# A change to a kernel

A Trainium2 kernel in raw Bass. Each change is traced through the code before it is run; then its result is given, and at the end why.

## The inputs

From the reference program:

~~~python
D_MODEL = 1024
BATCH = 1
SEQ = 512
DEPTH = 1
ATTN_HEADS = 8
HEAD_DIM = 64
ATTN_WIDTH = ATTN_HEADS * HEAD_DIM
CONV_GROUPS = 8
CONV_CH = D_MODEL - ATTN_WIDTH
MIX_WIDTH = ATTN_WIDTH + CONV_CH
IN_COLS = 3 * ATTN_WIDTH + 2 * CONV_CH
CONV_KERNEL = 31
MOBA_BLOCK = 256
MOBA_TOPK = 3
Q_CHUNK = 128
NUM_BUCKETS = 32
MAX_DISTANCE = 128
D_FF = -(-8 * D_MODEL // (3 * 256)) * 256
RMS_EPS = 1e-6
LN_EPS = 1e-5
NEG_INF = -1e30
ATTN_SCALE = HEAD_DIM ** -0.5
DEPTH_2 = 2
ROT_DIM = HEAD_DIM // 4
ROPE_THETA = 500000.0
Q_BLOCK = 128
EPS = 1e-6
FOX_HEADS = D_MODEL // (2 * HEAD_DIM)
FOX_WIDTH = FOX_HEADS * HEAD_DIM
FOX_FGATE_BIAS = 3.0
DIFF_V_DIM = 2 * HEAD_DIM
DIFF_HEADS = D_MODEL // (2 * DIFF_V_DIM)
DIFF_WIDTH = DIFF_HEADS * DIFF_V_DIM
DSA_HEADS = D_MODEL // (2 * HEAD_DIM)
DSA_NOPE = HEAD_DIM - ROT_DIM
DSA_WIDTH = DSA_HEADS * HEAD_DIM
DSA_KV_RANK = 128
IDX_HEADS = 4
IDX_DIM = 64
IDX_TOPK_MAX = 256
SB_HEADS = D_MODEL // (2 * HEAD_DIM)
D_FF_2 = 2816
def setup_inputs(seed=0):
    out = dict(first_inputs(seed))
    for name, value in second_inputs(seed + 1).items():
        if name != "x":
            out[name + "_2"] = value
    return out
def setup_inputs(seed=0):
    import zlib
    import numpy as np
    out = dict(_drawn_inputs(seed))
    spreads = {}
    factors = {'mix_norm_g': 3.44,
     'conv_ln_g': 2.782,
     'ffn_norm_g': 3.068,
     'ffn_norm_2': 2.965,
     'final_norm_2': 8.077,
     'ev_fgate_b_2': 26.624,
     'ev_subln_2': 4.281,
     'od_kv_norm_2': 8.0,
     'ffn_conv_b_2': 2.908}
    for name, (base, spread) in spreads.items():
        noise = np.random.default_rng([zlib.crc32(name.encode()), seed]).standard_normal(out[name].shape)
        drawn = base * np.exp(spread * noise) if base else spread * noise
        out[name] = __import__('jax').numpy.asarray(drawn.astype(out[name].dtype))
    for name, factor in factors.items():
        out[name] = (out[name] * factor).astype(out[name].dtype)
    return out
~~~

## The kernel

This version passes the check below. Parts that the changes do not touch are left out, as marked.

~~~python
# ... lines 1 to 4 stand in the diff
from concourse import mybir
F32 = mybir.dt.float32
F32R = mybir.dt.float32r
BF16 = mybir.dt.bfloat16
I32 = mybir.dt.int32
ALU = mybir.AluOpType
ACT = mybir.ActivationFunctionType
AX = mybir.AxisListType
P = 128
S = 512
D = 1024
DC = D // P
HD = 64
HEADS = 8
FF = 2816
FC = FF // P
# ... lines 21 to 24 left out
IDXH = 4
TOPK = min(256, S // 4)
DIFFH = 4
SCALE = HD ** -0.5
# ... lines 29 to 31 left out
LN_EPS = 1e-5
LAM_INIT = 0.8 - 0.6 * math.exp(-0.3 * 0)
MAGIC = 12582912.0
# ... lines 35 to 41 stand in the diff
    BASE[_name], PAIR[_name] = _n, _o
    _n += _k
    _o += 4 if _name.startswith("down") else _k
NSLAB = _n
# ... lines 46 to 69 left out
QKV = {"in1": 0, "in2": 6, "in3": 19}
# ... lines 71 to 100 left out
UNITS = plan_units()
AHEAD = 3
def filler_steps():
    plan, step = {}, 0
    for i in range(-AHEAD, 24):
        count = 2 if i < 21 or i == 23 else 3
        plan[i] = [(6 + (step + k) // 8, (step + k) % 8) for k in range(count)]
        step += count
# ... lines 109 to 115 stand in the diff
LATER = {26: 0, 27: 1, 28: 2, 30: 3}
def runs_of(t):
    return [UNITS[t][i:i + 16] for i in range(0, len(UNITS[t]), 16)]
SEMS = (
    "consts", "add0", "pos_in", "bias_in", "rows_out", "bias_out", "fg_out", "nc_in",
    "whi", "wlo", "slab",
    "sq", "sums", "root", "rstd", "u",
    "ahi", "alo", "x",
    "gains", "sq3", "acc", "acc2", "acc3", "afree", "r23_act", "r23_dve", "rtok_mm", "rtok", "evg", "ev",
    "lin", "fconv", "fstep", "silu", "h", "hhi", "hlo",
    "pad", "glu_g", "glu", "taps", "ln_sum", "ln_act", "ln_dve", "brow_mm", "brow_ev", "masks",
# ... lines 127 to 133 stand in the diff
)
def build(nc, weights, vectors, x_in, positions, bias_rows, buckets, uk, uv,
          squares, ramp, out):
    ctx = ExitStack()
    decay_dram = nc.dram_tensor("decay_rows_scratch", (HEADS, S), F32, kind="Internal").ap()
    rows_dram = nc.dram_tensor("bias_rows_scratch", (HEADS, 640), F32, kind="Internal").ap()
    with ctx:
        def sb(name, shape, dt=F32):
            return ctx.enter_context(nc.sbuf_tensor(name, shape, dt))
# ... lines 143 to 146 left out
        raw = sb("raw", [P, 2, 2048])
        w_hi = sb("w_hi", [P, 2, 2048], F32R)
        w_lo = sb("w_lo", [P, 2, 2048], F32R)
        tmp = sb("tmp", [P, 6, S])
# ... lines 151 to 163 left out
        def area(*wanted):
            with ExitStack() as here:
                return [here.enter_context(nc.sbuf_tensor(n, s, d)) for n, s, d in wanted]
# ... lines 167 to 177 left out
        ring3, pT3, qk3, v3, ckv, v4, wuk, wuv, iwq, score, selm, max8 = area(
            *[(n + "3", s, d) for n, s, d in common],
            ("qk3", [P, 16, S], F32), ("v3", [P, QT, 512], F32), ("ckv", [P, S], F32),
            ("v4", [P, QT, 512], F32), ("wuk", [RANK, 4, P], F32), ("wuv", [P, 512], F32), ("iwq", [P, QT, IDXH], F32),
# ... lines 182 to 184 left out
        RING = {1: ring1, 2: ring2, 3: ring3}
        PT = {1: pT1, 2: pT2, 3: pT3}
        QK = {1: qk1, 2: qk2, 3: qk3}
# ... lines 188 to 195 stand in the diff
        def lane_rows(lane):
            return slice(HD * lane, HD * lane + HD)
        def lane_ring(u, lane):
            return RING[u.t][:, (2 * u.n + lane) % 8, 0:u.w]
        def lane_scores(u, lane):
            pair = 0 if shared(u) else u.n % 2
            return ps[:, 2 * pair + lane, 0:u.w]
# ... lines 203 to 211 left out
        sem = {name: ctx.enter_context(nc.semaphore("s_" + name)) for name in SEMS}
        landed = [ctx.enter_context(nc.semaphore(f"s_landed{j}")) for j in range(2)]
# ... lines 214 to 219 left out
        def _(sp):
            sp.dma_start(vec[:, :], vectors).then_inc(sem["consts"], 16)
            sp.dma_start(sq_f[:, :, :], squares[:, :, :]).then_inc(sem["consts"], 16)
            for c in range(0, DC, 2):
                sp.dma_start(xT[:, c, :], x_in[c]).then_inc(s_x[c], 16)
            for n in range(2):
                sp.dma_start(raw[:, n, :], weights[n]).then_inc(landed[n], 16)
            with sp.Fori(0, NSLAB // 2 - 1) as i:
# ... lines 228 to 233 stand in the diff
            sp.wait_ge(s_out, 16 * DC)
        @block.gpsimd
        def _(pool):
            def wait(name, value):
                pool.wait_ge(sem[name], value)
# ... lines 239 to 249 left out
            def add_squares(k):
                for c in range(1, DC):
                    wait("sq", DC * NORM[k] + c + 1)
# ... lines 253 to 257 left out
            for c in range(1, 6):
                for squares_in, first, total, name in (("sq", 0, 3, "acc2"), ("sq3", 2, 5, "acc3")):
# ... lines 260 to 263 left out
                    nc.gpsimd.tensor_tensor(tmp[:, total, :], tmp[:, first if c == 1 else total, :],
                                            tmp[:, first + step * (c % 2), :], ALU.add).then_inc(sem[name], 1)
# ... lines 266 to 268 left out
            for h in range(HEADS):
                row = bass.AP(tensor=decay_dram.tensor, offset=h * S, ap=[[0, P], [1, S]])
                pool.dma_start(ncb[:, h, :], row).then_inc(sem["nc_in"], 16)
            wait("nc_in", 16 * HEADS)
            wait("cq_ev", 1)
            for u in runs_of(2)[1]:
# ... lines 275 to 283 left out
                nc.gpsimd.tensor_tensor(own, own, tri_b.unsqueeze(1).to_broadcast([P, 2, P]), ALU.add
                                        ).then_inc(sem["dec"], 1)
            add_squares(4)
            add_squares(5)
# ... lines 288 to 294 stand in the diff
        @block.tensor
        def _(pe):
            def wait(name, value):
                pe.wait_ge(sem[name], value)
            def slab_waits(n, o):
                wait("wlo", n + 1)
# ... lines 301 to 327 left out
            def project(name, j, fill=None, halves=(0, 1), tokens=False):
                n, o = BASE[name] + j, PAIR[name] + j
                slab_waits(n, o)
                bank = 2 * (o % 2)
                if tokens:
                    last = token_major(n % 2, bank)
                else:
                    last = feature_major(n % 2, bank, a_hi, a_lo, 0, DC, True, True, fill, halves)
                last.then_inc(sem["slab"], 1)
# ... lines 337 to 363 left out
                    last.then_inc(sem["slab"], 1)
# ... lines 365 to 379 left out
                        pe.wait_ge(sem["wlo"], i * 2 + (n + 1))
                        pe.wait_ge(sem[free], i * 2 + (value + j))
                        feature_major(n % 2, 2 * (o % 2), a_hi, a_lo, 0, DC, True, True
                                      ).then_inc(sem["slab"], 1)
# ... lines 384 to 387 left out
            def ffn_down(name, f, k):
                for p in range(4):
                    k0 = 0
                    for t, nk in enumerate(DOWN_K):
                        n = BASE[name] + 3 * p + t
                        o = PAIR[name] + p
                        wait("wlo", n + 1)
                        if t == 0:
                            wait(*BANK_FREE[o - 2])
                        fill = (lambda c: wait("hlo", FC * f + c + 1)) if p == 0 else None
                        feature_major(n % 2, 2 * (o % 2), h_hi, h_lo, k0, nk, t == 0, t == 2,
                                      fill).then_inc(sem["slab"], 1)
# ... lines 400 to 406 left out
            def scores(u):
# ... lines 408 to 410 left out
                elif u.n >= 2:
                    wait("taken", 2 * (u.n - 1))
                if u.kind == "diff" and u.first:
                    wait("rope", 5 + u.p)
                if u.kind == "fox" and u.first and u.p % 2 == 0:
                    wait("qkv", QKV["in2"] + (9 if u.p == 0 else 12))
                if u.t == 2 and u.n == ALONE:
                    wait("qkv", QKV["in2"] + 13)
# ... lines 419 to 429 stand in the diff
                        qq, kk = qk3[f, 4 + u.p, q], qk3[f, KEYS[u.p], 0:u.w]
                    else:
                        c = 8 if u.kind in ("diff", "sb") else 0
                        qq, kk = QK[u.t][f, c + u.p, q], QK[u.t][f, c + 4 + u.p, 0:u.w]
                    m = pe.matmul(lane_scores(u, lane), qq, kk, start=True, stop=u.kind != "sb")
                    if u.kind != "sb":
                        m.then_inc(sem["sc"], 1)
                if u.kind == "sb":
                    for lane in range(2):
                        pe.matmul(lane_scores(u, lane)[:, u.w - P:u.w], ident_b[:, :], causal[:, 385:513],
                                  start=False, stop=True).then_inc(sem["sc"], 1)
# ... lines 441 to 452 left out
            def values(u):
# ... lines 454 to 456 left out
                if u.t == 2 and u.first and u.p % 2 == 0:
                    j = {"diff": (6, 7), "fox": (10, 13)}[u.kind][u.p // 2]
                    wait("qkv", QKV["in2"] + j)
# ... lines 460 to 462 left out
                if u.kind == "sb" and u.m == 0:
                    wait("dv", 5)
                    wait("k_ev", 4)
# ... lines 466 to 480 left out
            def expand_values(t):
                if t == 0:
                    pe.wait_ge(sem["l3_in"], 32)
                    wait("kv_dve", 2)
                    wait("lg_relu", 12)
                if t >= 2:
                    wait("v_ev", t - 1)
                pe.matmul(ps[:, 6 + t % 2, :], ckv[:, t * P:(t + 1) * P], wuv[:, :], start=True, stop=True
                          ).then_inc(sem["v_mm"], 1)
            def expand_keys(p):
                if p < 2:
                    wait("v_ev", p + 3)
                else:
                    wait("k_ev", p - 1)
                pe.matmul(ps[:, 6 + p % 2, :], wuk[:, p, :], ckv[:, :], start=True, stop=True
                          ).then_inc(sem["k_mm"], 1)
            def filler(name, j, step):
# ... lines 498 to 504 stand in the diff
                    t, dst = step // 2, ps[:, 2 + step // 4, (step // 2 % 2) * 256:(step // 2 % 2) * 256 + 256]
                    for k in range(step % 2 * 4, step % 2 * 4 + 4):
                        c = k * 256
# ... lines 508 to 511 left out
                if step == 7:
                    last.then_inc(sem["slab"], 1)
            def attend(run, steps={}):
                n, kind = len(run), run[0].kind
                for i in range(-AHEAD, n + 4):
                    if i + AHEAD < n:
                        scores(run[i + AHEAD])
                    for j, step in steps.get(i, ()):
                        filler(f"in{run[0].t}", j, step)
                    if 0 <= i < n:
                        turn(run[i])
                    if 1 <= i <= n:
                        values(run[i - 1])
                    if 0 <= i - 3 < n and run[i - 3].last and run[i - 3].kind == "diff":
                        h = run[i - 3].p
                        wait("df_sq", h + 1)
                        if i < n and run[i].kind != "diff":
                            wait("pt", 2 * run[i].n + 2)
                        if h:
                            wait("df_ln", h)
                        pe.matmul(ps[:, BT + 1, :], ones, tmp[:, 0, :], start=True, stop=True
                                  ).then_inc(sem["df_sum"], 1)
# ... lines 534 to 588 left out
            def latent():
                wait("kv_sq", 1)
                wait("rtok", 2)
                pe.matmul(ps[:, 6, :], ones, tmp[:, 2, :], start=True, stop=True).then_inc(sem["kv_sum"], 1)
            def index_logits(b):
                for h in range(IDXH):
                    g = (QT - 1 - b) * IDXH + h
                    if g >= IDXH:
                        wait("lg_relu", g - IDXH + 1)
                    elif h == IDXH - 1:
                        wait("kv_root", 1)
                    f = slice(HD * (h % 2), HD * (h % 2) + HD)
                    pe.matmul(ps[:, LOGIT_BANK[h], 0:P * (b + 1)], qk3[f, 2 + h // 2, b * P:(b + 1) * P],
                              qk3[f, 1, 0:P * (b + 1)], start=True, stop=True).then_inc(sem["lg_mm"], 1)
            project("in3", 0, in_fill("norm5"))
            late_sum(5)
            project("in3", 1)
            wait("rstd", ROOT[5])
            token_rows(tmp[:, 5, :])
            wait("qkv", QKV["in3"] + 1)
# ... lines 609 to 634 stand in the diff
            out_proj("out3", "att3")
            ffn_up("up3", "norm6", 6)
            ffn_down("down3", 2, 7)
        @block.scalar
        def _(act):
            A = nc.scalar
            def wait(name, value):
                act.wait_ge(sem[name], value)
            def split(n):
                if n >= NSLAB:
                    return
                act.wait_ge(landed[n % 2], 16 * (n // 2 + 1))
                if n >= 2:
                    wait("slab", n - 1)
                A.copy(w_hi[:, n % 2, :], raw[:, n % 2, :]).then_inc(sem["whi"], 1)
            def squares_of(k, c):
# ... lines 651 to 660 left out
                A.activation(tmp[:, c % 2, :], xT[:, c, :], ACT.Square).then_inc(sem["sq"], 1)
# ... lines 662 to 707 left out
                A.activation(tmp[:, c % 2, :], xT[:, c, :], ACT.Square).then_inc(sem["sq"], 1)
# ... lines 709 to 739 left out
                        act.wait_ge(sem["slab"], i * 2 + (n + 1))
# ... lines 741 to 746 left out
            def ffn_conv(name, f):
                cols = COL["ffn2" if f == 1 else "ffn3"]
                with act.Fori(0, FC // 2) as i:
                    act.preload_act_table_set("silu_and_others")
                    for j in range(2):
                        n, before = BASE[name] + j, FC * (f - 1) + j
                        act.wait_ge(sem["slab"], i * 2 + (n + 1))
                        act.wait_ge(landed[n % 2], i * 16 + 16 * ((n + 2) // 2 + 1))
                        A.copy(w_hi[:, n % 2, :], raw[:, n % 2, :]).then_inc(sem["whi"], 1)
                        for g in (1, 0):
                            if g:
                                act.wait_ge(sem["evg"], i * 2 + (FC * f + j + 1))
                                act.wait_ge(sem["hlo"], i * 2 + (FC * f + j - 1))
                            else:
                                act.wait_ge(sem["ev"], i * 2 + (FC * f + j + 1))
                                act.wait_ge(sem["h"], i * 2 + (FC * f + j))
# ... lines 763 to 768 left out
                        act.wait_ge(sem["h"], i * 2 + (FC * f + j + 1))
                        A.copy(h_hi[:, i * 2 + j, :], tmp[:, 3 + j, :]).then_inc(sem["hhi"], 1)
            def exps(u):
                for lane in range(2):
                    slot = (2 * u.n + lane) % 8
                    wait("taken", 2 * u.n + lane + 1)
                    e = lane_ring(u, lane)
                    A.activation(e, e, ACT.Exp, bias=stat[:, slot, 0:1], scale=-1.0,
                                 accum_out=stat[:, slot, 1:2]).then_inc(sem["ex"], 1)
            def sticks(u):
                if u.n >= 4:
                    wait("tr", 2 * (u.n - 4) + 2)
                for lane in range(2):
                    wait("sc", 2 * u.n + lane + 1)
                    A.activation(lane_ring(u, lane), lane_scores(u, lane), ACT.Sigmoid, scale=-1.0
                                 ).then_inc(sem["taken"], 1)
            def move(u):
                if u.n >= 2:
                    wait("pv", u.n - 1)
                if u.kind == "sb" and u.m == 0:
                    wait("dv", 5)
                for lane in lanes_of(u):
                    diff = u.kind == "diff"
# ... lines 792 to 802 stand in the diff
                                      ).then_inc(sem["rot_odd" if pair % 2 else "rot_even"], 16)
            def out_chunk(u):
                return (4 if u.kind in ("diff", "sb") else 0) + u.p
            def attend(run, filled={}, spare=lambda i: None):
                n, kind = len(run), run[0].kind
                ends = {i: u for i, u in enumerate(run) if u.last}
                for i in range(-AHEAD, n + 6):
# ... lines 810 to 829 left out
                    if u is not None:
                        if u.kind == "fox" and u.p == 0:
                            wait("slab", BASE["in2"] + 13)
# ... lines 833 to 865 left out
            for j in range(10):
# ... lines 867 to 876 left out
                if j >= 4:
                    wait("slab", n + 1)
                    bank = ps[:, 2 * (o % 2):2 * (o % 2) + 2, :]
                    if j < 8:
                        A.activation(qk1[:, 2 * (j - 4):2 * (j - 4) + 2, :], bank, ACT.Copy,
                                     scale=SCALE if j < 6 else 1.0).then_inc(sem["qkv"], 1)
                    else:
                        A.copy(v1[:, :, 256 * (j - 8):256 * (j - 7)], bank.rearrange(
                            "p b (t c) -> p (b t) c", c=256)).then_inc(sem["qkv"], 1)
            act.preload_act_table_set("natural_log_exp_and_others")
            attend(runs_of(1)[0], spare=lambda i: split(BASE["out1"] + 1) if i == -1 else None)
            for c in range(4):
                wait("ln_dve", c + 1)
                A.activation(tmp[:, c, :], cacc[:, c, :], ACT.Square).then_inc(sem["ln_act"], 1)
# ... lines 891 to 907 left out
            for j in range(6):
                split(BASE["in2"] + j + 2)
                if j == 0:
# ... lines 911 to 915 left out
                    A.activation(fg[:, 1, :], fg[:, 1, :], ACT.Ln, bias=vec[0:HEADS, COL["one"]:COL["one"] + 1]
                                 ).then_inc(sem["fg_act"], 1)
                    wait("partners", 1)
# ... lines 919 to 956 stand in the diff
                        elif h == IDXH - 1:
# ... lines 958 to 967 stand in the diff
            out_phase("down3", 7)
            root(7)
        @block.vector
        def _(dve):
            Vv = nc.vector
            def wait(name, value):
                dve.wait_ge(sem[name], value)
            def split(n):
                if n >= NSLAB:
                    return
                wait("whi", n + 1)
                Vv.tensor_tensor(w_lo[:, n % 2, :], raw[:, n % 2, :], w_hi[:, n % 2, :].bitcast(F32),
                                 ALU.subtract).then_inc(sem["wlo"], 1)
# ... lines 981 to 984 left out
            def normed(k, name):
                split(0)
                wait("rstd", ROOT[k])
                for c in range(DC + 1):
                    if c < DC:
                        if c >= 2:
                            wait("alo", LOWS[name] + c - 1)
                        Vv.scalar_tensor_tensor(out=tmp[:, 2 + c % 2, :], in0=xT[:, c, :],
                                                scalar=col("gain", DC * k + c), in1=tmp[:, 5, :],
                                                op0=ALU.mult, op1=ALU.mult).then_inc(sem["u"], 1)
# ... lines 995 to 1002 left out
            def out_phase(name):
                per = 3 if name.startswith("down") else 1
                for p in range(4):
                    for t in range(per):
                        n = BASE[name] + per * p + t
                        if t == per - 1:
                            wait("slab", n + 1)
                            bank = 2 * ((PAIR[name] + p) % 2)
# ... lines 1011 to 1063 left out
                        dve.wait_ge(sem["slab"], i * 2 + (n + 1))
# ... lines 1065 to 1067 left out
                                         ALU.subtract).then_inc(sem["wlo"], 1)
# ... lines 1069 to 1080 left out
            def ffn_conv(name, f):
                cols = COL["ffn2" if f == 1 else "ffn3"]
                with dve.Fori(0, FC // 2) as i:
                    for j in range(2):
                        n, o = BASE[name] + j, PAIR[name] + j
                        before = FC * (f - 1) + j
                        dve.wait_ge(sem["slab"], i * 2 + (n + 1))
# ... lines 1088 to 1092 left out
                                         ALU.subtract).then_inc(sem["wlo"], 1)
                        for tap in (1, 0):
                            for g in (1, 0):
# ... lines 1096 to 1101 left out
                                to = tmp[:, 3 + j if g else 2, lag:S]
# ... lines 1103 to 1112 left out
            for lo, hi, n in ((0, 1, 5), (0, 2, 11), (0, 3, 11), (0, 4, 4 * TAPS - 27)):
                for _ in range(n):
                    done = [sum(c == d for d, _ in tap_order) for c in range(4)]
# ... lines 1116 to 1118 left out
            def taps(count):
                for _ in range(count):
# ... lines 1121 to 1125 left out
                    if j == 0:
                        wait("glu", c + 1)
                        Vv.tensor_scalar(cacc[:, c, :], src, col("conv_w", c * TAPS), col("conv_b", c),
                                         ALU.mult, ALU.add).then_inc(sem["taps"], 1)
# ... lines 1130 to 1136 left out
            def move_features(name, j, dst, scale, halves=2, pair=None):
                n, o = BASE[name] + j, PAIR[name] + j
                wait("slab", n + 1)
                bank = 2 * (o % 2 if pair is None else pair)
                rows = (r23[:, :] if name == "in2" else tmp[:, 5, :]).unsqueeze(1).to_broadcast([P, halves, S])
                Vv.scalar_tensor_tensor(out=dst, in0=ps[:, bank:bank + halves, :], scalar=scale, in1=rows,
                                        op0=ALU.mult, op1=ALU.mult).then_inc(sem["qkv"], 1)
            def move_tokens(name, j, v, c0, pair=None):
                n, o = BASE[name] + j, PAIR[name] + j
                wait("slab", n + 1)
                bank = 2 * (o % 2 if pair is None else pair)
# ... lines 1148 to 1157 stand in the diff
                wait("rope_t", r + 1)
                wait("rope_c", r + 1)
                Vv.tensor_tensor(x, x, sc, ALU.add).then_inc(sem["rope"], 1)
            def taken(u):
                if u.n >= 4:
                    wait("tr", 2 * (u.n - 4) + 2)
                if u.kind == "diff" and u.m == 3:
                    wait("rope", 8)
                for lane in range(2):
                    h = 2 * u.p + lane
                    slot = (2 * u.n + lane) % 8
                    dst, src = lane_ring(u, lane), lane_scores(u, lane)
                    wait("sc", 2 * u.n + lane + 1)
# ... lines 1171 to 1180 left out
                    Vv.tensor_tensor_reduce(out=dst, in0=src, in1=mask, scale=-1.0, scalar=3e38, op0=ALU.add,
                                            op1=ALU.min, accum_out=stat[:, slot, 0:1]).then_inc(sem["taken"], 1)
            def sb_left(u):
                for lane in range(2):
                    wait("taken", 2 * u.n + lane + 1)
                    back = lane_ring(u, lane)[:, ::-1]
                    Vv.tensor_tensor_scan(back, back, back, 1.0, ALU.mult, ALU.bypass).then_inc(sem["pr"], 1)
# ... lines 1188 to 1210 left out
            def attend(run, spare=lambda i: None, filled={}):
                n, kind = len(run), run[0].kind
                ends = {i: u for i, u in enumerate(run) if u.last}
                name = f"att{run[0].t}"
                for i in range(-AHEAD, n + 6):
                    a = i + AHEAD
                    if a < n and run[a].kind != "sb":
                        if run[a] is runs_of(3)[1][0]:
                            latent_masks()
                        taken(run[a])
                    if 0 <= a - 1 < n:
                        if run[a - 1].kind == "sb":
                            sb_left(run[a - 1])
                        else:
                            factors(run[a - 1])
                    spare(i)
                    if i - 1 in filled:
                        split(BASE["in2"] + filled[i - 1] + 2)
                    if i in filled:
                        filled_slab(filled[i])
                    u = evicted(run, i)
                    if u is not None:
                        fills[name] += 1
                        c = (4 if u.kind == "sb" else 0) + u.p
                        wait("ahi", FILL[name] + fills[name])
                        Vv.tensor_tensor(a_lo[:, c, :], ps[:, BO + u.group % 2, :],
                                         a_hi[:, c, :].bitcast(F32), ALU.subtract).then_inc(sem["oev"], 1)
                    if i - 5 in ends and ends[i - 5].kind == "diff":
                        u = ends[i - 5]
                        wait("df_root", u.p + 1)
                        Vv.scalar_tensor_tensor(out=qk2[:, 8 + u.p, :], in0=ps[:, BO + u.group % 2, :],
                                                scalar=small[:, 6:7], in1=tmp[:, 0, :], op0=ALU.mult,
                                                op1=ALU.mult).then_inc(sem["oev"], 1)
                    if filled and i in LATER:
                        u = ends[4 * LATER[i] + 3]
                        fills[name] += 1
                        low(4 + u.p, qk2[:, 8 + u.p, :], FILL[name] + fills[name])
# ... lines 1248 to 1338 left out
            Vv.memset(ring2[:, 6:8, :], 0.0).then_inc(sem["partners"], 1)
            for j in range(6):
                n, o = BASE["in2"] + j, PAIR["in2"] + j
                if j == 0:
                    wait("slab", n + 1)
                    wait("r23_dve", 2)
                    Vv.tensor_tensor(fg[:, 0, :], ps[0:HEADS, 2 * (o % 2), :], r23[0:HEADS, :], ALU.mult
                                     ).then_inc(sem["qkv"], 1)
                    wait("qkv", QKV["in2"] + 1)
# ... lines 1348 to 1356 left out
                for c in range(2 * j - 2, 2 * j) if 1 <= j < 5 else ():
                    Vv.scalar_tensor_tensor(out=xT[:, c, :], in0=xT[:, c, :], scalar=col("gain", DC * 2 + c),
                                            in1=tmp[:, 0, :], op0=ALU.mult, op1=ALU.mult).then_inc(sem["x"], 1)
# ... lines 1360 to 1362 left out
                if j == 1:
# ... lines 1364 to 1366 left out
                    Vv.tensor_tensor_scan(fg[:, 1, :], fg[:, 2, :], fg[:, 2, :], 0.0, ALU.add, ALU.bypass
                                          ).then_inc(sem["fg_dve"], 1)
                    wait("fg_dve", 3)
# ... lines 1370 to 1382 stand in the diff
            wait("rstd", ROOT[5])
            Vv.memset(ring3[:, 0:4, :], 0.0).then_inc(sem["partners"], 1)
            rounds = sorted((r + (0, 3, 6)[2 - b], 2 - b, b, r) for b in range(3) for r in range(TOPK // 8))
            rounds = [(b, r) for _, _, b, r in rounds]
            done_top, last_of = [0], {}
            def top_rounds(count):
                def replace(k):
                    b, r = rounds[k]
                    wait("top8", k + 1)
                    Vv.match_replace(score[:, b, 0:P * (b + 2)], max8[:, b, :], score[:, b, 0:P * (b + 2)],
                                     TAKEN).then_inc(sem["topr"], 1)
                    last_of[b] = k + 1
                first, end = done_top[0], min(done_top[0] + count, len(rounds))
                for k in range(first, end):
                    b, r = rounds[k]
                    same = k > first and rounds[k - 1][0] == b
                    if same:
                        replace(k - 1)
                    if b in last_of:
                        wait("topr", last_of[b])
                    Vv.max(max8[:, b, :], score[:, b, 0:P * (b + 2)]).then_inc(sem["top8"], 1)
                    if k > first and not same:
                        replace(k - 1)
                if end > first:
                    replace(end - 1)
                done_top[0] = end
            def index_scores():
                wait("iw_tr", 1)
                Vv.tensor_scalar(iwq[:, :, :], ps[:, 7, :].rearrange("p (t f) -> p t f", f=P)[:, :, 32:36],
                                 IDXH ** -0.5, None, ALU.mult).then_inc(sem["iw_ev"], 1)
# ... lines 1413 to 1415 left out
            def add_heads(b):
                for h in range(IDXH):
                    g = (QT - 1 - b) * IDXH + h
                    wait("lg_relu", g + 1)
                    wait("score", 3 + g)
                    dst = score[:, b - 1, 0:P * (b + 1)]
                    Vv.scalar_tensor_tensor(out=dst, in0=tmp[:, LOGIT_TILE[h], 0:P * (b + 1)],
                                            scalar=iwq[:, b, h:h + 1], in1=dst, op0=ALU.mult,
                                            op1=ALU.add).then_inc(sem["score"], 1)
# ... lines 1425 to 1491 stand in the diff
                    split(BASE["out3"] + 1)
                if 0 <= i < 16:
                    top_rounds(2 if i in (2, 3) else 1)
            def latent_masks():
                top_rounds(len(rounds))
# ... lines 1497 to 1499 left out
                for b in range(3):
                    Vv.tensor_scalar(selm[:, b + 1, 0:P * (b + 2)], score[:, b, 0:P * (b + 2)], TAKEN / 2, NEG,
                                     ALU.is_gt, ALU.mult).then_inc(sem["selm"], 1)
# ... lines 1503 to 1515 left out
    return np.stack([np.ones((P, P)), np.eye(P)], axis=1).astype(np.float32)
# ... lines 1517 to 1524 left out
def pack_weights(w_in, w_out, w_gate, w_up, w_down, ev_in, ev_out, od_in, od_out, ffn_in, ffn_out):
    r = lambda a, n: np.arange(a, a + n)
    none = lambda n: np.full(n, -1)
# ... lines 1528 to 1539 left out
    both = np.concatenate([w_gate, w_up], axis=1)
    halves = [np.concatenate([r(P * j, P), r(FF + P * j, P)]) for j in range(FC)]
    res += slabs(both, halves)
# ... lines 1543 to 1545 left out
                 + [r(256 * j, 256) for j in (0, 2, 4, 1, 3, 5)])
    res += slabs(ev_out, every)
    res += slabs(ffn_in[0], halves)
# ... lines 1549 to 1556 stand in the diff
    return np.stack(res).reshape(len(res), P, 2048)
def pack_vectors(gains, conv_w, conv_b, ln_g, ln_b, ffn_w, ffn_b, subln, kv_norm, fgate_b, lams):
    v = np.zeros((P, NCOL), np.float32)
    def put(name, a):
        v[:a.shape[0], COL[name]:COL[name] + a.shape[1]] = a
    put("gain", np.concatenate([g.reshape(DC, P).T for g in gains], axis=1))
    put("conv_w", conv_w.T.reshape(4, P, TAPS).transpose(1, 0, 2).reshape(P, 4 * TAPS))
    for name, a in (("conv_b", conv_b), ("ln_g", ln_g), ("ln_b", ln_b)):
        put(name, a.reshape(4, P).T)
    for layer, name in enumerate(("ffn2", "ffn3")):
        both = np.concatenate([ffn_w[layer], ffn_b[layer][None]], axis=0)
        put(name, both.reshape(4, 2, FC, P).transpose(3, 2, 1, 0).reshape(P, FC * 8))
    put("subln", subln.reshape(P, 1))
    put("kv_norm", kv_norm.reshape(P, 1))
    put("fgate_b", fgate_b.reshape(HEADS, 1))
    put("lam", np.stack(lams, axis=1))
# ... lines 1573 to 1579 stand in the diff
    return v
def kernel(**inputs):
    import concourse.bacc as bacc
    from concourse.bass_utils import run_bass_kernel_spmd
    a = {k: np.asarray(v) for k, v in inputs.items()}
    nc = bacc.Bacc("TRN2", target_bir_lowering=False, num_devices=1)
    bias_rows = np.concatenate([a["rel_bias"], np.full((1, HEADS), NEG, np.float32)], axis=0)
# ... lines 1587 to 1615 left out
~~~

## The check

Each version is built for the chip and then run in the instruction-level simulator with its race detector on. The run must end, and the outputs must be finite and agree with the reference within bounds. A version can fail by a data race, a semaphore race, a deadlock, NaN or inf, wrong values, a read of memory that it has not written, or a refusal by the build. The simulator fills memory that was never written with NaN and refuses most reads of bytes that still belong to an earlier tile.

## Change 1, to the kernel above

~~~diff
--- before.py
+++ after.py
@@ -1,4 +1,5 @@
 from contextlib import ExitStack
+import itertools
 import math
 import numpy as np
 import concourse.bass as bass
@@ -35,7 +36,7 @@
 TWO_PI = (6.28125, 0.0019350051879882812, 3.019915981956753e-07)
 PHASES = [("in1", 10), ("out1", 4), ("up1", FC), ("down1", 12),
           ("in2", 13), ("out2", 4), ("up2", FC), ("down2", 12),
-          ("in3", 11), ("out3", 4), ("up3", FC), ("down3", 12)]
+          ("in3", 10), ("out3", 4), ("up3", FC), ("down3", 12)]
 BASE, PAIR = {}, {}
 _n = _o = 0
 for _name, _k in PHASES:
@@ -109,7 +110,7 @@
     return plan
 STEPS = filler_steps()
 FILLED = {i: steps[-1][0] for i, steps in STEPS.items() if steps[-1][1] == 7}
-STEPS3 = {-3: [(10, 0), (10, 1), (10, 2)], -2: [(10, 3), (10, 4), (10, 5)], -1: [(10, 6), (10, 7)]}
+STEPS3 = {-3: [(9, 0), (9, 1), (9, 2)], -2: [(9, 3), (9, 4), (9, 5)], -1: [(9, 6), (9, 7)]}
 TOKENS = (5, 6, 9, 12)
 ALONE = 16 + 24 + AHEAD
 ALONE3 = 53
@@ -127,7 +128,7 @@
     "rope_dve", "rope_act",
     "qkv", "partners", "rot_even", "rot_odd", "rope_t", "rope_c", "rope", "fg_ev", "fg_act", "fg_dve", "cq_mm", "cq_ev", "age", "dec",
     "lam_dve", "lam_mm", "lam_act",
-    "l3_in", "kv_sq", "kv_sum", "kv_root", "kv_dve", "v_mm", "v_ev", "k_mm", "k_ev", "iw_tr", "iw_ev",
+    "l3_in", "ik_in", "kr_in", "kv_sq", "kv_sum", "kv_root", "kv_dve", "v_mm", "v_ev", "k_mm", "k_ev", "iw_tr", "iw_ev",
     "lg_mm", "lg_relu", "score", "top8", "topr", "selm",
     "sc", "taken", "ex", "rc", "pr", "tr", "pt", "pv", "v_shift", "dv",
     "df_e2", "df_sq", "df_sum", "df_ln", "df_root", "oev",
@@ -188,8 +189,9 @@
         V = {1: v1, 2: v2, 3: v3}
         ps = ctx.enter_context(nc.psum_tensor("ps", [P, 8, 512], F32))
         BX, BT, BO = 3, 4, 6
-        PARTNER = {(t, pair): 6 if (t, pair) == (2, 3) else 2 * (pair % 2)
-                   for t, first in ((2, 0), (3, 4)) for pair in range(first, first + 4)}
+        ROPES = [(2, 8 + 2 * pair, 2) for pair in range(4)] + [(3, 0, 1), (3, 2, 2), (3, 4, 2), (3, 6, 2)]
+        ROPED = list(itertools.accumulate(count for _, _, count in ROPES))
+        PARTNER = [6 if pair == 3 else 2 * (pair % 2) for pair in range(len(ROPES))]
         v_plain, v_steps = pT3, (cosT, sinT, wuv)
         KEYS = (1, 2, 3, 0)
         LOGIT_BANK, LOGIT_TILE = (7, 4, 5, 6), (0, 1, 2, 4)
@@ -228,6 +230,9 @@
                 for j in range(2):
                     sp.wait_ge(sem["wlo"], i * 2 + (j + 1))
                     sp.dma_start(raw[:, j, :], weights[i * 2 + (j + 2)]).then_inc(landed[j], 16)
+            if NSLAB % 2:
+                sp.wait_ge(sem["wlo"], NSLAB - 2)
+                sp.dma_start(raw[:, 0, :], weights[NSLAB - 1]).then_inc(landed[0], 16)
             for c in range(DC):
                 sp.wait_ge(sem["x"], DC * UPDATE["norm7"] + c + 1)
                 sp.dma_start(out[c], xT[:, c, :]).then_inc(s_out, 16)
@@ -288,7 +293,7 @@
             wait("slab", BASE["in3"])
             pool.dma_start(wuk[:, :, :], uk).then_inc(sem["l3_in"], 16)
             pool.dma_start(wuv[:, :], uv).then_inc(sem["l3_in"], 16)
-            wait("qkv", QKV["in3"] + 9)
+            wait("qkv", QKV["in3"] + 8)
             pool.dma_start(v3[1:P, :, :], v_plain[0:P - 1, :, :]).then_inc(sem["v_shift"], 16)
             pool.dma_start(v3[0:1, 1:QT, :], v_plain[P - 1:P, 0:QT - 1, :]).then_inc(sem["v_shift"], 16)
             add_squares(6)
@@ -419,11 +424,11 @@
                 if u.t == 1 and u.n < 2:
                     wait("qkv", 5 + u.n)
                 if u.kind == "sb" and u.m == 0:
+                    wait("qkv", QKV["in3"] + 9)
+                if u.n == ALONE3:
                     wait("qkv", QKV["in3"] + 10)
-                if u.n == ALONE3:
-                    wait("qkv", QKV["in3"] + 11)
                 if u.kind == "dsa" and u.m == 0:
-                    wait("rope", 16)
+                    wait("rope", ROPED[7])
                 for lane in range(2):
                     f = lane_rows(lane)
                     if u.kind == "dsa":
@@ -498,7 +503,7 @@
                 n = BASE[name] + j
                 if step == 0:
                     wait("wlo", n + 1)
-                    wait("qkv", QKV[name] + (j if name == "in2" else j - 1))
+                    wait("qkv", QKV[name] + j)
                 if name == "in3" or j not in TOKENS:
                     last = feature_major(n % 2, 2, a_hi, a_lo, step, 1, step == 0, step == DC - 1, at=step)
                 else:
@@ -609,26 +614,26 @@
             for t in range(QT):
                 m = pe.transpose(ps[:, 7, t * P:(t + 1) * P], qk3[:, 0, t * P:(t + 1) * P], ident)
             m.then_inc(sem["iw_tr"], 1)
-            project("in3", 2, halves=(0,))
-            project("in3", 3)
+            project("in3", 2)
             latent()
-            wait("rope", 12)
+            wait("rope", ROPED[5])
+            wait("ik_in", 32)
             wait("iw_ev", 1)
             index_logits(3)
+            project("in3", 3)
+            index_logits(2)
             project("in3", 4)
-            index_logits(2)
+            index_logits(1)
             project("in3", 5)
-            index_logits(1)
-            project("in3", 6)
             expand_values(0)
             expand_values(1)
-            project("in3", 7, tokens=True)
+            project("in3", 6, tokens=True)
             expand_values(2)
             expand_values(3)
-            project("in3", 8, tokens=True)
+            project("in3", 7, tokens=True)
             expand_keys(0)
             expand_keys(1)
-            project("in3", 9)
+            project("in3", 8)
             expand_keys(2)
             expand_keys(3)
             attend(UNITS[3], STEPS3)
@@ -792,11 +797,12 @@
                     wait("tr", 2 * u.n + (2 if diff else lane + 1))
                     A.copy(PT[u.t][:, (2 * u.n + lane) % 4, 0:u.w], ps[:, BT + lane, 0:u.w]
                            ).then_inc(sem["pt"], 2 if diff else 1)
-            def partners(t, pair, chunk):
+            def partners(pair):
+                t, chunk, count = ROPES[pair]
                 if pair >= 2:
-                    wait("rope", 2 * pair - 2)
-                rows, slot = QK[t][:, chunk:chunk + 2, :], PARTNER[t, pair]
-                to = RING[t][:, slot:slot + 2, :]
+                    wait("rope", ROPED[pair - 2])
+                rows, slot = QK[t][:, chunk:chunk + count, :], PARTNER[pair]
+                to = RING[t][:, slot:slot + count, :]
                 for base in (0, HD):
                     for a, b in ((0, 8), (8, 0)):
                         act.dma_start(to[base + a:base + a + 8, :, :], rows[base + b:base + b + 8, :, :]
@@ -919,38 +925,35 @@
                 if j >= 1:
                     if j < 5:
                         wait("qkv", QKV["in2"] + j + 1)
-                        partners(2, j - 1, 8 + 2 * (j - 1))
+                        partners(j - 1)
             attend(UNITS[2], FILLED)
             late_phase("out2", 4)
             ffn_conv("up2", 1)
             late_down("down2", 5)
             root(5)
-            for j in range(11):
-                if j < 10:
-                    split(BASE["in3"] + j + 2)
+            for j in range(9):
+                split(BASE["in3"] + j + 2)
                 if j == 0:
                     wait("partners", 2)
-                if j < 2:
-                    wait("qkv", QKV["in3"] + j + 1)
-                    partners(3, 4 + j, 2 * j)
-                if j in (4, 5):
-                    wait("qkv", QKV["in3"] + j)
-                    partners(3, 2 + j, 2 * j - 4)
-                if j == 9:
-                    act.preload_act_table_set("sigmoid_and_others")
+                    wait("qkv", QKV["in3"] + 1)
+                    partners(4)
+                    A.activation(tmp[:, 2, :], ckv[:, :], ACT.Square).then_inc(sem["kv_sq"], 1)
+                if j == 1:
+                    wait("qkv", QKV["in3"] + 2)
+                    partners(5)
+                    wait("rope", ROPED[4])
+                    for to in (0, HD):
+                        act.dma_start(qk3[to:to + HD, 1, :], qk3[HD:P, 0, :]).then_inc(sem["ik_in"], 16)
                 if j == 2:
-                    wait("qkv", QKV["in3"] + 3)
-                    A.activation(tmp[:, 2, :], ckv[:, :], ACT.Square).then_inc(sem["kv_sq"], 1)
-                if j == 3:
                     wait("kv_sum", 1)
                     A.activation(tmp[:, 4, :], ps[:, 6, :], ACT.Ln, bias=col("eps"), scale=1.0 / RANK
                                  ).then_inc(sem["kv_root"], 1)
                     wait("kv_root", 1)
                     A.activation(tmp[:, 3, :], tmp[:, 4, :], ACT.Exp, scale=-0.5).then_inc(sem["kv_root"], 1)
-                if 3 <= j < 6:
-                    b = 6 - j
+                if 2 <= j < 5:
+                    b = 5 - j
                     for h in range(IDXH):
-                        g = IDXH * (j - 3) + h
+                        g = IDXH * (j - 2) + h
                         wait("lg_mm", g + 1)
                         if g >= IDXH:
                             wait("score", 3 + g - IDXH + 1)
@@ -958,10 +961,18 @@
                             wait("kv_root", 2)
                         A.activation(tmp[:, LOGIT_TILE[h], 0:P * (b + 1)], ps[:, LOGIT_BANK[h], 0:P * (b + 1)],
                                      ACT.Relu).then_inc(sem["lg_relu"], 1)
-                if j in (6, 7):
-                    for t in (2 * j - 12, 2 * j - 11):
+                if j == 3:
+                    wait("kv_dve", 1)
+                    act.dma_start(qk3[HD:HD + 16, 0, :], qk3[0:16, 0, :]).then_inc(sem["kr_in"], 16)
+                if j in (3, 4):
+                    wait("qkv", QKV["in3"] + j)
+                    partners(3 + j)
+                if j in (5, 6):
+                    for t in (2 * j - 10, 2 * j - 9):
                         wait("v_mm", t + 1)
                         A.copy(v4[:, t, :], ps[:, 6 + t % 2, :]).then_inc(sem["v_ev"], 1)
+                if j == 8:
+                    act.preload_act_table_set("sigmoid_and_others")
             attend(UNITS[3], spare=lambda i: split(BASE["out3"] + 1) if i == 0 else None)
             late_phase("out3", 6)
             ffn_conv("up3", 2)
@@ -1148,10 +1159,11 @@
                 Vv.tensor_tensor(v[:, :, c0:c0 + 256], ps[:, bank:bank + 2, :].rearrange(
                     "p b (t c) -> p (b t) c", c=256), small[:, 8:12].unsqueeze(2).to_broadcast([P, QT, 256]),
                     ALU.mult).then_inc(sem["qkv"], 1)
-            def rope(t, r, chunk):
-                x = QK[t][:, chunk, :]
-                sc = RING[t][:, PARTNER[t, r // 2] + r % 2, :]
-                pair = r // 2
+            def rope(r):
+                pair = next(i for i, done in enumerate(ROPED) if r < done)
+                t, chunk, count = ROPES[pair]
+                k = r - (ROPED[pair] - count)
+                x, sc = QK[t][:, chunk + k, :], RING[t][:, PARTNER[pair] + k, :]
                 wait("rot_odd" if pair % 2 else "rot_even", 64 * (pair // 2 + 1))
                 Vv.tensor_tensor(sc, sc, sinT[:, :], ALU.mult).then_inc(sem["rope_t"], 1)
                 Vv.tensor_tensor(x, x, cosT[:, :], ALU.mult).then_inc(sem["rope_c"], 1)
@@ -1370,13 +1382,13 @@
                     Vv.tensor_scalar(fg[:, 2, :], fg[:, 1, :], -1.0, None, ALU.mult).then_inc(sem["fg_dve"], 1)
                 if 2 <= j < 6:
                     for r in (2 * (j - 2), 2 * (j - 2) + 1) if j < 5 else ():
-                        rope(2, r, 8 + r)
+                        rope(r)
                 if j == 5:
                     wait("cq_mm", 1)
                     Vv.tensor_copy(cq_t[:, :, :], ps[:, 7, 0:QT * 8].rearrange("p (t h) -> p t h", h=HEADS)
                                    ).then_inc(sem["cq_ev"], 1)
                     wait("cq_ev", 1)
-            attend(UNITS[2], lambda i: rope(2, 8 + i, 16 + i) if i in (-2, -1) else None, FILLED)
+            attend(UNITS[2], lambda i: rope(8 + i) if i in (-2, -1) else None, FILLED)
             late_phase("out2", "norm4", 4)
             ffn_conv("up2", 1)
             late_down("down2", "norm5", 5)
@@ -1425,67 +1437,67 @@
             def value_steps():
                 wait("v_shift", 32)
                 wait("v_mm", 4)
-                wait("rope", 16)
+                wait("rope", ROPED[7])
                 for b in range(QT - 1):
                     Vv.tensor_tensor(v_steps[b][:, :], v3[:, b, :], v_plain[:, b, :], ALU.subtract
                                      ).then_inc(sem["dv"], 1)
                 wait("dv", QT)
                 Vv.tensor_tensor(v3[0:P - 1, :, :], v3[0:P - 1, :, :], v_plain[0:P - 1, :, :], ALU.subtract
                                  ).then_inc(sem["dv"], 1)
-            for j in range(11):
-                if j == 10:
-                    break
+            for j in range(9):
                 if j == 0:
-                    move_features("in3", 0, qk3[:, 0:2, :], 1.0)
+                    wait("slab", BASE["in3"] + 1)
+                    bank = 2 * (PAIR["in3"] % 2)
+                    Vv.scalar_tensor_tensor(out=qk3[:, 0, :], in0=ps[:, bank, :], scalar=1.0, in1=tmp[:, 5, :],
+                                            op0=ALU.mult, op1=ALU.mult)
+                    Vv.scalar_tensor_tensor(out=ckv[:, :], in0=ps[:, bank + 1, :], scalar=1.0, in1=tmp[:, 5, :],
+                                            op0=ALU.mult, op1=ALU.mult).then_inc(sem["qkv"], 1)
                 elif j == 1:
                     move_features("in3", 1, qk3[:, 2:4, :], 1.0)
-                elif j == 2:
-                    move_features("in3", 2, ckv[:, :].unsqueeze(1), 1.0, halves=1)
-                elif j < 7:
-                    move_features("in3", j, qk3[:, 2 * (j - 3) + 4:2 * (j - 3) + 6, :], SCALE)
-                elif j < 9:
+                elif j < 6:
+                    move_features("in3", j, qk3[:, 2 * (j - 2) + 4:2 * (j - 2) + 6, :], SCALE)
+                elif j < 8:
                     wait("rtok", 2)
-                    move_tokens("in3", j, v_plain, 256 * (j - 7))
+                    move_tokens("in3", j, v_plain, 256 * (j - 6))
                 else:
-                    move_features("in3", j, qk3[:, 2 * (j - 9) + 12:2 * (j - 9) + 14, :], 1.0)
-                if j < 10:
-                    split(BASE["in3"] + j + 2)
+                    move_features("in3", j, qk3[:, 12:14, :], 1.0)
+                split(BASE["in3"] + j + 2)
                 if j == 1:
-                    Vv.memset(v3[0:1, 0, :], 0.0).then_inc(sem["dv"], 1)
                     token_roots(2)
+                    wait("iw_tr", 1)
+                    rope(8)
                     index_scores()
-                    rope(3, 8, 0)
-                    wait("rope", 9)
+                    rope(9)
+                    rope(10)
+                if j == 2:
+                    wait("ik_in", 32)
                     Vv.tensor_scalar(qk3[:, 0, :], qk3[:, 0, :], col("rope_rows"), None, ALU.mult
                                      ).then_inc(sem["kv_dve"], 1)
-                    rope(3, 9, 1)
-                if j == 2:
-                    rope(3, 10, 2)
-                    rope(3, 11, 3)
-                if j == 3:
                     wait("kv_root", 2)
                     Vv.scalar_tensor_tensor(out=ckv[:, :], in0=ckv[:, :], scalar=col("kv_norm"),
                                             in1=tmp[:, 3, :], op0=ALU.mult, op1=ALU.mult
                                             ).then_inc(sem["kv_dve"], 1)
-                if 3 <= j < 6:
+                if 2 <= j < 5:
                     wait("iw_ev", 1)
-                    add_heads(6 - j)
+                    add_heads(5 - j)
+                if j == 5:
+                    Vv.memset(v3[0:1, 0, :], 0.0).then_inc(sem["dv"], 1)
+                    rope(11)
+                    rope(12)
                 if j == 6:
-                    rope(3, 12, 4)
-                    rope(3, 13, 5)
-                if j == 7:
-                    rope(3, 14, 6)
-                    rope(3, 15, 7)
-                if 4 <= j < 10:
-                    top_rounds(6 if j < 9 else 3)
-                if j in (8, 9):
-                    for p in (2 * j - 16, 2 * j - 15):
+                    rope(13)
+                    rope(14)
+                if 3 <= j < 9:
+                    top_rounds(6 if j < 8 else 3)
+                if j in (7, 8):
+                    wait("kr_in", 16)
+                    for p in (2 * j - 14, 2 * j - 13):
                         wait("k_mm", p + 1)
                         Vv.tensor_tensor(qk3[:, KEYS[p], :], ps[:, 6 + p % 2, :], qk3[:, 0, :], ALU.add
                                          ).then_inc(sem["k_ev"], 1)
             def between(i):
                 if i == 0:
-                    move_features("in3", 10, qk3[:, 14:16, :], 1.0, pair=1)
+                    move_features("in3", 9, qk3[:, 14:16, :], 1.0, pair=1)
                 if i == -1:
                     value_steps()
                 if i == 1:
@@ -1549,8 +1561,8 @@
     down(ffn_out[0])
     ckv, ckr, ciq, ciw, cik, sq = 512, 640, 656, 912, 916, 980
     res += slabs(od_in, [
-        np.concatenate([r(ckr, 16), none(16), r(ciw, 4), none(28), r(ckr, 16), none(48), r(cik, 64), r(cik, 64)]),
-        r(ciq, 256), r(ckv, 128), r(0, 256), r(256, 256)] + [r(sq + 256 * j, 256) for j in (0, 1, 4, 5, 2, 3)])
+        np.concatenate([r(ckr, 16), none(16), r(ciw, 4), none(28), r(cik, 64), r(ckv, 128)]),
+        r(ciq, 256), r(0, 256), r(256, 256)] + [r(sq + 256 * j, 256) for j in (0, 1, 4, 5, 2, 3)])
     res += slabs(od_out, every)
     res += slabs(ffn_in[1], halves)
     down(ffn_out[1])
@@ -1573,7 +1585,7 @@
     row = np.arange(P) % HD
     inv = (np.float32(500000.0) ** (-np.arange(0, 16, 2, dtype=np.float32) / np.float32(16))).astype(np.float32)
     put("freq", np.where(row < 16, inv[row % 8], 0).astype(np.float32)[:, None])
-    put("rope_rows", (row < 16).astype(np.float32)[:, None])
+    put("rope_rows", (np.arange(P) < 16).astype(np.float32)[:, None])
     put("rot_sign", np.where(row < 8, -1, 1).astype(np.float32)[:, None])
     for name, value in (("half_pi", math.pi / 2), ("eps", EPS), ("ln_eps", LN_EPS), ("one", 1.0)):
         v[:, COL[name]] = value
~~~

### Trace

1. Hunks, in diff order.
- Import of `itertools`.
- `PHASES`: in3 goes from 11 to 10 slabs, so NSLAB goes from 148 to 147.
- `STEPS3`: the filler becomes j=9.
- `SEMS`: `ik_in` and `kr_in` are added.
- `ROPES`, `ROPED`, `PARTNER` replace the dictionary.
- SP: a tail load of the odd slab into `raw[:, 0]`, on `landed[0]`.
- Pool: the v3 shift waits for qkv +8.
- PE: score waits +9, +10 and ROPED[7]; filler wait +j; new in3 order.
- ACT: `partners(pair)`, a 9-trip in3 loop, DMAs into `qk3[:,1]` and `qk3[64:80,0]`.
- DVE: `rope(r)`, a 9-trip loop, slab 0 split into `qk3[:,0]` and `ckv`.
- Host: slab 0 repacked; `rope_rows` limited to rows below 16.

2. Slab numbers. in1..down1 take 48 slabs and in2..down2 take 51, so BASE in3=99. New BASE: out3=109, up3=113, down3=135. PAIR in3=83, out3=93, up3=97, down3=119. Layer 2 has BASE 61, 65, 87 and PAIR 53, 57, 79 for the same three phases. All of these are odd, as are the new ones, so the new slot and bank parities already occur there. QKV in3=19 is unaffected.

3. Does the odd count break the loader? `Fori(0, NSLAB // 2 - 1)` runs i=0..71 and loads slabs 2..145. The tail waits `wlo` 145, which means slabs 0..144 are split, so raw slot 0 (slab 144) is free; the DVE split itself waited `whi`, so ACT's read is over too. It loads slab 146 into slot 146%2=0. `split(146)` waits landed[0] at 16*74, and slabs 0,2,..,146 number 74. Slab 144's DMA had completed before, so no other DMA is in flight on that semaphore. Closed.

4. Host packing. 16+16+4+28+64+128=256 columns. Half 0 holds kr in rows 0-15, iw in 32-35 and ik in 64-127; half 1 holds ckv. The slabs number 1+1+2+6=10. q of sb lands in j=4,5 (chunks 8..11), v in j=6,7, k in j=8,9 (chunks 12..15). The moves use `2 * (j - 2) + 4` for j=2..5, tokens `256 * (j - 6)`, then 12:14 and 14:16. These agree.

5. Rope tables. ROPED=[2,4,6,8,9,11,13,15], PARTNER=[0,2,0,6,0,2,0,2]. r=0 gives pair 0, chunk 8; r=7 gives pair 3, chunk 15. r=8 gives pair 4, chunk 0; r=9,10 give chunks 2,3; r=11,12 chunks 4,5; r=13,14 chunks 6,7. The `rot_even` wait for pair 4 is 64*3, and pairs 0,2,4 have posted 64 each. `partners(6)` waits rope 9, so ring slot 0 is released by rope(8). `partners(7)` waits rope 11, so slots 2,3 are released. Ring slots 0..3 are zeroed before `partners` 2. Closed.

6. The first DVE operation of trip 0 has no increment: `out=qk3[:, 0, :]`, followed by the `ckv` operation with `qkv`. Can a reader waiting for qkv 20 see the first unfinished? The Trainium skill's VectorE page calls the queue strict FIFO, but warns that a following DVE operation can read stale data without a wait. Here the first reader is PE or a DMA after the second operation's completion increment, and that second operation is a full 512-element pass. The kept code relies on the same completion order: `top_rounds` reads `score[:, 1]` at (b=1, r=0) after waits on `top8` of later DVE operations, with no wait on the last `score` increment in the printed lines. Both inputs are legal, one in PSUM banks 2,3 (o=83), one in tmp 5. A small residue of doubt stays.

7. Chunk 0 order. PE waits qkv +1 and transposes, posting `iw_tr`. `partners(4)` reads chunk 0 by DMA. DVE waits `iw_tr`, then rope(8) waits rot_even 192 before it writes. ACT waits rope 9 and copies `qk3[64:128,0]` into both halves of chunk 1, 32 in all. DVE waits `ik_in` 32 before the mask multiply. The removed `wait("rope", 9)` is thus covered through the DMA. Rope touches rows 0-15 and 64-79 only in effect, since `freq` is zero elsewhere; the iw rows are transposed earlier in any case.

8. Kr copy. The mask leaves rows 0-15; ACT waits `kv_dve` 1 and copies them to rows 64-79. DVE waits `kr_in` 16 before each `k_ev` round. p=3 overwrites chunk 0 last. p=0 overwrites chunk 1 after the logits, since DVE has passed lg_relu 12 at j=4. Closed.

9. Earlier Square of ckv into tmp 2. Could norm5 tiles still be in use there? The qkv +1 increment follows project 0, which consumes every a_hi/a_lo chunk (the `in_fill` body is left out). `latent` reads tmp 2 before the logits are issued, and ACT waits `kv_sum` before any relu. Tile 4 waits `kv_root` 2. Bank 6 is guarded by `rtok` 2, then by `kv_root` 1 for h=3. Closed as far as printed.

10. Deadlock walk, first trips. ACT j=0: split(101) needs slab 100, project 0. ACT j=1: split(102), partners(5), then it blocks on rope 9. DVE j=1: move 1, split(102), token_roots, `iw_tr`, rope(8). PE supplies `iw_tr` after project 1 without needing ACT's later trips. Rope 9, 10 need partners(5), issued before ACT blocks. PE's project 2 needs wlo 102, which DVE j=0 supplies.

11. Middle trips. PE latent needs kv_sq (ACT j=0) and rtok (DVE j=1). `index_logits(3)` needs rope 11, ik_in 32, iw_ev, kv_root 1: all from DVE j=1 and ACT j=1,2. DVE j=2 waits kv_root 2 and lg_relu 4, which ACT j=2 gives. Project 3 needs wlo 103 from DVE j=1. At j=3, ACT relus wait score 4..7 from add_heads(3); PE's `index_logits(2)` waits lg_relu 1..4. partners(6) waits qkv +3 (move 2) and partners(7) qkv +4 (move 3). No cycle.

12. Last trips. `v_mm` 1,2 go to ACT j=5 and 3,4 to j=6; expand_keys(0) waits v_ev 3. DVE j=7 takes k_mm 1,2; project 8 comes after expand_keys(1), DVE j=8 then takes k_mm 3,4. split(108) is at j=7 and split(109) at j=8. Slab 109 needs slab count 108, project 8. Top rounds are 5*6+3=33, as before; round (b=1,r=0) falls at j=3 after add_heads(2), and (b=0,r=0) is the twelfth, at j=4 after add_heads(1).

13. PSUM at the start of attention. Project 8 has o=91, bank 2; the filler also writes banks 2,3. Does the filler overtake the move? It waits qkv +9, moves 0..8. Scores in banks 0,1 follow move 7 (o=90), covered by +9. The filler is moved with `pair=1` at i=0; unit 53 waits +10. out3 starts at o=93, bank 2, after PE itself has passed +10, and after the last `values` waited for `pt`. Closed.

14. v side. The memset of `v3[0:1, 0]` is moved to j=5 and still comes before value_steps' `dv` QT (1+3). Pool waits +8, after tokens j=6,7. Value steps overwrite cosT/sinT after rope 15. Unprinted waits on the old counts cannot be tested; BANK_FREE's body is left out.

15. Weighing. No fault was met. The riskiest new access is the mask multiply of `qk3[:,0]` against the ik copies, closed by `wait("ik_in", 32)`; the uncounted first operation on slab 0 leaves a lesser doubt about the detector. The forecast is a pass.

Verdict before the run: it passes the check (chance of passing: 87 in 100).

### Result

The version passed the check.

## Why change 1 passed

A near version failed with a data race:

~~~text
PsumBankConflict: PSUM bank conflict (core 0): PE WRITE(ps) and the earlier DVE READ(ps) both use PSUM bank 7, partitions 0-31, and nothing orders them: the earlier instruction is DVE instruction #1035 and engine PE is only synchronized with DVE instructions through #1034.
Prior Instruction I-10148 : DVE TensorScalarPtr wait:S[s_iw_tr]>=1 out=[dt.float32@iwq_set:[[16, 128], [1, 16]]] in=[dt.float32@ps_set+3616:[[4096, 128], [128, 4], [1, 4]], 0.5] op0=AluOpType.mult reverse0=False op1=AluOpType.bypass reverse1=False apply_transpose=False is_tensor_scalar_addr=False is_scalar_tensor_tensor=False is_tensor_tensor_scan=False negate_second_output=False  update:S[s_iw_ev]++1
[cut]
~~~

From that version to this one:

~~~diff
--- before.py
+++ after.py
@@ -619,7 +619,7 @@
             wait("rope", ROPED[5])
             wait("ik_in", 32)
+            wait("iw_ev", 1)
             index_logits(3)
             project("in3", 3)
-            wait("iw_ev", 1)
             index_logits(2)
             project("in3", 4)
@@ -1466,7 +1466,8 @@
                     token_roots(2)
                     wait("iw_tr", 1)
-                    for r in (8, 9, 10):
-                        rope(r)
+                    rope(8)
                     index_scores()
+                    rope(9)
+                    rope(10)
                 if j == 2:
                     wait("ik_in", 32)
~~~

The tightest spot is PSUM bank 7. PE transposes into it and posts `iw_tr`. DVE's `index_scores` reads it (`ps[:, 7, :]`) and posts `iw_ev`. `index_logits(3)` then writes bank 7 first, since `LOGIT_BANK` starts with 7. Here `wait("iw_ev", 1)` stands before `index_logits(3)`, so the read is over.

The near version had that wait after `index_logits(3)` and called `index_scores()` after `rope(8)`, `rope(9)` and `rope(10)`. PE's only late DVE wait was `wait("rope", ROPED[5])`, which is 11, the increment of `rope(10)`. The message fits: PE is synchronized through #1034 (likely that add), and the prior read is #1035, which waits `s_iw_tr` and updates `s_iw_ev`. The writer is given only as PE; likely the first matmul of `index_logits(3)`.

In this version `index_scores` also precedes `rope(9)`, so the rope wait falls after the read too. Either hunk alone was not run. The kernel before the change had the same `iw_ev` wait before `index_logits(3)`.

The deciding rule is in the message and in the Trainium skill's PSUM page: two engines must not touch one bank and quadrant unordered. On a chip that collision raises an error and can corrupt reads.

The trace in hindsight. The forecast was right. Step 11 lists `iw_ev` among the needs of `index_logits(3)`, but only for the deadlock walk. No step tests the bank 7 read against the logits write, and step 15 names the mask multiply as riskiest instead.

Step 6 is false in "VectorE page calls the queue strict FIFO": the TensorE and PSUM pages say that. The recounted slab, rope, round and semaphore numbers hold.

The pass settles step 6's doubt for the detector. The near message agrees, since it credits PE with DVE instructions "through #1034", a prefix of the queue. The chip is not settled by it. Step 9 rested partly on the left-out `in_fill` body, step 13 on left-out `values` lines and step 14 on `BANK_FREE`.

To carry over. When a reordering moves a PSUM read past the increments that another engine waits for, find the next writer of that bank and check that its wait proves the read complete, for example by counting the read itself or a later compute instruction of the reader.
